# A change to a kernel

A Trainium2 kernel in raw Bass. Each change is traced through the code before it is run; then its result is given, and at the end why.

## The inputs

From the reference program:

~~~python
D_MODEL = 1024
BATCH = 1
SEQ = 256
DEPTH = 1
EPS = 1e-6
GRID_W = 64
D_MIX = D_MODEL
GLA_HEADS = 4
GLA_DK = 64
GLA_DV = 128
GLA_KEY_WIDTH = GLA_HEADS * GLA_DK
GLA_WIDTH = GLA_HEADS * GLA_DV
GLA_GATE_RANK = 16
GLA_GATE_NORM = 16.0
GLA_CHUNK = 64
ATT_HEADS = 8
ATT_KV_HEADS = 2
ATT_HEAD_DIM = 64
ATT_WIDTH = ATT_HEADS * ATT_HEAD_DIM
ATT_KV_WIDTH = ATT_KV_HEADS * ATT_HEAD_DIM
Q_BLOCK = 128
ROPE_THETA = 10000.0
N_GROUPS = 8
EXPERTS_PER_GROUP = 8
N_EXPERTS = N_GROUPS * EXPERTS_PER_GROUP
TOP_K = 2
D_EXPERT = 512
MOE_BLOCK = 128
IN_SIZES = (GLA_KEY_WIDTH, GLA_KEY_WIDTH, GLA_WIDTH, GLA_WIDTH,
            GLA_GATE_RANK, GLA_GATE_RANK,
            ATT_WIDTH, ATT_KV_WIDTH, ATT_KV_WIDTH)
D_IN = 2336
N_MEM = 256
NORM_EPS = 1e-6
NEG_INF = -1e30
MIX_WIDTH = D_MODEL
MOBA_WIDTH = MIX_WIDTH // 2
RET_WIDTH = MIX_WIDTH - MOBA_WIDTH
MOBA_HEAD_DIM = 64
MOBA_HEADS = MOBA_WIDTH // MOBA_HEAD_DIM
MOBA_BLOCK = 256
MOBA_TOPK = 3
MOBA_Q_BLOCK = 32
def setup_inputs(seed=0):
    out = dict(first_inputs(seed))
    for name, value in second_inputs(seed + 1).items():
        if name != "x":
            out[name + "_2"] = value
    return out
def setup_inputs(seed=0):
    import zlib
    import numpy as np
    out = dict(_drawn_inputs(seed))
    spreads = {}
    factors = {'gla_up_fwd_bias': 2.936,
     'gla_out_gain': 3.78,
     'q_norm_gain': 2.859,
     'k_norm_gain': 2.768,
     'b_group': 4.863,
     'b_expert': 5.897,
     'att_out_gain': 4.025,
     'norm2_gain': 2.816}
    for name, (base, spread) in spreads.items():
        noise = np.random.default_rng([zlib.crc32(name.encode()), seed]).standard_normal(out[name].shape)
        drawn = base * np.exp(spread * noise) if base else spread * noise
        out[name] = __import__('jax').numpy.asarray(drawn.astype(out[name].dtype))
    for name, factor in factors.items():
        out[name] = (out[name] * factor).astype(out[name].dtype)
    return out
~~~

## The kernel

This version passes the check below. Parts that the changes do not touch are left out, as marked.

~~~python
from contextlib import ExitStack
import numpy as np
import concourse.bass as bass
from concourse import mybir
F32 = mybir.dt.float32
I32 = mybir.dt.int32
ALU = mybir.AluOpType
ACT = mybir.ActivationFunctionType
AX = mybir.AxisListType
P = 128
SEQ, D = 256, 1024
TT = SEQ // P
KD = D // P
EPS = 1e-6
GLA_H, GLA_DK, GLA_DV, GLA_CHUNK, GLA_RANK = 4, 64, 128, 64, 16
GATE_NORM = 16.0
GQA_H, GQA_KV, HD = 8, 2, 64
NG, EPG, NE, F_EXP = 8, 8, 64, 512
# ... lines 19 to 24 left out
POST_SLOTS = (2, 3, 4, 5, 0)
# ... lines 26 to 37 left out
RING, SLOT = 6, 4096
TOK = 32
BATCH = 4
NB = NE // BATCH
MAX_ROUNDS = SEQ // TOK
# ... lines 43 to 46 left out
PRE_UNITS = 8
FAR = 4096.0
GQA_PAIRS = [(0, 2), (1, 3), (4, 6), (5, 7)]
MOE_UNITS = [(part, q) for q in range(BATCH) for part in ("gate", "up", "down")]
assert len(MOE_UNITS) == 2 * RING
def shape_constants():
# ... lines 53 to 56 left out
    half = GLA_CHUNK // 2
# ... lines 58 to 61 left out
    cols = {
# ... lines 63 to 68 left out
        "rounds": np.tile(TOK * np.arange(1, MAX_ROUNDS), (P, 1)),
# ... lines 70 to 83 left out
    at, n = {}, 0
    for name, a in cols.items():
        at[name] = (n, n + a.shape[1])
# ... lines 87 to 110 left out
def build(nc, t_in, consts, out):
    c1_at, c2_at = consts["c1_at"], consts["c2_at"]
    with ExitStack() as ctx:
# ... lines 114 to 116 left out
        for signal, stages in (
# ... lines 118 to 124 left out
            for group in stages.split():
                names = group.split("+")
                for i, stage in enumerate(names):
# ... lines 128 to 152 left out
        def S(name):
            name = counted.get(name, (name,))[0]
            if name not in sems:
                sems[name] = ctx.enter_context(nc.semaphore(name))
            return sems[name]
        def at(name, value):
            _, base, stride = counted.get(name, (name, 0, 1))
            return S(name), base + stride * value
# ... lines 161 to 167 left out
        big = sb("big", 6144)
# ... lines 169 to 175 left out
        stat = sb("stat", 128)
# ... lines 177 to 183 left out
        ident = C1("ident")
        bank = [ctx.enter_context(nc.psum_tensor(f"bank{i}", [P, 512], F32)) for i in range(8)]
# ... lines 186 to 190 left out
        proj = big[:, 0:TT * D_IN].rearrange("p (t c) -> p t c", t=TT)
# ... lines 192 to 205 left out
        small = big[:, TT * D_IN:6144]
# ... lines 207 to 219 left out
        negmax = stat[:, 64:80]
        esum = stat[:, 80:96]
        ersum = stat[:, 96:112]
        cut_at = [0]
        def cut(n):
            cut_at[0] += n
            return big[:, cut_at[0] - n:cut_at[0]]
        w_route = aux[:, 6144:6144 + KD * 72].rearrange("p (k e) -> p k e", k=KD)
        b_route = aux[:, 6720:6792]
        y_batch = cut(D)
        temps_at = [0]
        def temp(n):
            temps_at[0] += n
            return y_batch[:, temps_at[0] - n:temps_at[0]]
        logits = temp(2 * 72).rearrange("p (t e) -> p t e", t=TT)
        rt = [temp(128).rearrange("p (t e) -> p t e", t=TT) for _ in range(3)]
        r8 = [temp(16).rearrange("p (t e) -> p t e", t=TT) for _ in range(6)]
        rg = [temp(16).rearrange("p (t e) -> p t e", t=TT) for _ in range(4)]
        rs = [temp(TT) for _ in range(12)]
        picked = cut(2 * NE).rearrange("p (t e) -> p t e", t=TT)
        gate_of = cut(2 * NE).rearrange("p (t e) -> p t e", t=TT)
        place = cut(TT * (NE + BATCH)).rearrange("p (t e) -> p t e", t=TT)
# ... lines 242 to 252 stand in the diff
        proj2 = big[:, :].rearrange("p (t c) -> p t c", t=TT)
        xn_flat = xn[:, :, :].rearrange("p t d -> p (t d)")
        c_kT = aux[:, 4096:6144].rearrange("p (k s) -> p k s", k=KD)
        c_v = aux[:, 0:2048].rearrange("p (t d) -> p t d", t=TT)
        mem = row_gain
        cv_weights = [aux[:, k * D:(k + 1) * D] for k in range(4)] + [xT_[:, 0:D], xT_[:, D:2 * D], mix_[:, 0:D], mix_[:, D:2 * D]]
        CV_COLS = CK_COLS = D // NB
# ... lines 260 to 266 left out
        in2_scale = stat[:, 112:114]
# ... lines 268 to 285 left out
        c_qT = big[:, 0:2048].rearrange("p (k s) -> p k s", k=KD)
        ffT = big[:, 0:KF * SEQ].rearrange("p (k s) -> p k s", k=KF)
# ... lines 288 to 290 left out
        down_V, down_Q, down_R = row_gain[:, 1, 0:512], row_gain[:, 1, 512:1024], big[:, 5632:6144]
# ... lines 292 to 295 left out
        P4_PARTS = [(DOWN_BANK["P4"], slice(0, 256)), (bank[7], slice(256, 512))]
        LAST_PARTS = [slice(512, 1024), slice(0, 256), slice(256, 512)]
# ... lines 298 to 308 left out
        for u, c in enumerate(IN2_UNITS):
# ... lines 310 to 322 left out
        for n, kn in enumerate(DOWN_UNITS):
# ... lines 324 to 339 left out
        def down_parts(n):
# ... lines 341 to 343 left out
            rows = [down_S[n][:, P * h * i:P * h * (i + 1)].rearrange("p (k s) -> p k s", k=h) for i in range(4)]
            act_rows = [[ffT[:, 4 * n + h * j:4 * n + h * (j + 1), t * P:(t + 1) * P] for j in range(2)] for t in range(TT)]
            return w, sums, rows, act_rows
# ... lines 347 to 356 left out
        def _(sp):
            for t in range(TT):
                sp.dma_start(x[:, t, :], x_rows[:, t, :]).then_inc(S(f"x_in{t}"), 16)
            for g, (c, n) in enumerate(IN_UNITS):
                src = chunks(t_in["w_in"][0])[:, :, c:c + n]
                dst = slot(g)[:, 0:KD * n].rearrange("p (k c) -> p k c", k=KD)
                if g == 0:
                    sp.dma_start(dst[:, 0:4, :], src[:, 0:4, :]).then_inc(S("w1_first"), 16)
                    sp.dma_start(dst[:, 4:8, :], src[:, 4:8, :]).then_inc(S("w1_in0"), 16)
                else:
                    sp.dma_start(dst, src).then_inc(S(f"w1_in{g}"), 16)
# ... lines 368 to 372 left out
            def moe_load(u, expert):
                part, _ = MOE_UNITS[u]
                w = t_in["w_" + part][0, expert].rearrange("e (p k) c -> p (e k c)", p=P)
                sp.dma_start(slot(PRE_UNITS + u), w).then_inc(S(f"moe_in{u % RING}"), 16)
            def last_load(expert):
                w = t_in["w_down"][0, expert].rearrange("e (p k) c -> p (e k c)", p=P)
                dst, h = slot(PRE_UNITS + 2 * RING - 1), SLOT // 2
                sp.dma_start(dst[:, 0:h], w[:, 0:h]).then_inc(S(f"moe_in{RING - 1}"), 16)
                sp.dma_start(dst[:, h:], w[:, h:]).then_inc(S("moe_half"), 16)
            def moe_slot_free(u, done):
                part, q = MOE_UNITS[u - RING]
                n = done + q + 1 if u >= RING else done - BATCH + q + 1
                sp.wait_ge(*at({"gate": "moe_g", "up": "moe_gu", "down": "moe_d"}[part], n))
            def experts_of(b, u):
                return bass.ds(b * BATCH + MOE_UNITS[u][1], 1)
            rows = chunks(t_in["w_ckv_2"][0])
            def resident(dst, k, n, c, signal):
                sp.dma_start(dst.rearrange("p (k c) -> p k c", k=n), rows[:, k:k + n, c:c + D]).then_inc(S(signal), 16)
# ... lines 391 to 429 left out
            rounds = sp.value_load(rounds_i[0:1, 0:1], min_val=1, max_val=MAX_ROUNDS)
# ... lines 431 to 438 left out
            for u, (src, view, signal, value) in enumerate(post):
                if u < POST_RING:
                    part, q = MOE_UNITS[RING + (POST_SLOTS[u] - G2) % RING]
                    sp.wait_ge(S("moe_d" if part == "down" else "moe_gu"), rounds * NE + (q + 2 - BATCH))
                else:
                    sp.wait_ge(*at(post[u - POST_RING][2], post[u - POST_RING][3]))
                dst = view(post_slot(u))
                if isinstance(src, tuple):
                    for w in range(2):
                        sp.dma_start(dst[:, :, w, :], src[w]).then_inc(S(f"w2_in{u % POST_RING}"), 16)
                else:
                    h = src.shape[1] // 2
                    sp.dma_start(dst[:, 0:h, :], src[:, 0:h, :]).then_inc(S(f"w2_in{u % POST_RING}"), 16)
                    sp.dma_start(dst[:, h:, :], src[:, h:, :]).then_inc(S(f"w2_in{u % POST_RING}"), 16)
# ... lines 453 to 457 left out
        def _(pool):
            def load(dst, src, name):
                pool.dma_start(dst, src).then_inc(S(name), 16)
# ... lines 461 to 474 left out
            def rstd(name, n, width, col, ready):
                pool.wait_ge(*at(f"{name}_ss", ready))
                pool.tensor_scalar(stat[:, col:col + n], stat[:, col:col + n], 1.0 / width, EPS, ALU.mult,
                                   ALU.add).then_inc(S("pool_chain"), 1)
# ... lines 479 to 542 left out
            pool.tensor_tensor(stat[:, 117:118], stat[:, 114:115], stat[:, 115:116], ALU.add).then_inc(S("pool_chain"), 1)
            pool.wait_ge(*at("pool_chain", pool_chain[0] + 1))
            pool.tensor_scalar(stat[:, 117:118], stat[:, 117:118], 1.0, EPS, ALU.mult, ALU.add).then_inc(S("pool_chain"), 1)
            pool.wait_ge(*at("pool_chain", pool_chain[0] + 2))
            pool.wait_ge(*at("last_ss", 3))
            pool.tensor_tensor(stat[:, 116:117], stat[:, 116:117], stat[:, 117:118], ALU.add).then_inc(S("pool_chain"), 1)
            pool.wait_ge(*at("pool_chain", pool_chain[0] + 3))
            pool.tensor_tensor(stat[:, 57:58], stat[:, 116:117], C1("neghalf", 0, 1), ALU.pow).then_inc(S("of_rstd"), 1)
        @block.tensor
        def _(pe):
# ... lines 553 to 596 left out
            def cross_attention(lag):
# ... lines 598 to 607 left out
                def turn(n):
# ... lines 609 to 655 left out
            for t in range(TT):
                pe.wait_ge(*at(f"x_in{t}", 16))
                transposes("n1", x, t, 4 + 2 * t)
                if t == 0:
                    pe.wait_ge(*at("firstgain_in", 16))
                    pe.transpose(bank[3][:, 0:KD], gain_rows[0:KD, :], ident[0:KD, 0:KD]).then_inc(S("colgain_tp"), 1)
# ... lines 662 to 668 left out
            pe.transpose(bank[7][:, 0:7 * KD], gain_rows, ident[0:7 * KD, 0:7 * KD]).then_inc(S("colgain_tp"), 1)
# ... lines 670 to 868 left out
            def gather(it, half):
                pe.wait_ge(*at("moe_sel", it + 1))
                for k in range(4 * half, 4 * half + 4):
                    for t in range(TT):
                        i = pe.matmul(bank[2 + half][:, (k % 4) * P:(k % 4 + 1) * P], xn[:, t, k * P:(k + 1) * P],
                                      sel[:, t, :], start=(t == 0), stop=(t == TT - 1))
                i.then_inc(S("moe_xg_mm"), 1)
            for half in range(2):
                gather(0, half)
            pe.wait_ge(*at("rounds_ready", 1))
            rounds = pe.value_load(rounds_i[0:1, 0:1], min_val=1, max_val=MAX_ROUNDS)
            with pe.Fori(0, rounds) as c, pe.Fori(0, NB) as b:
                it = c * NB + b
                def arrive(part, q):
                    u = MOE_UNITS.index((part, q))
                    pe.wait_ge(*at(f"moe_in{u % RING}", it * 32 + 16 * (u // RING + 1)))
                def hidden(part, q, dst, signal):
                    arrive(part, q)
                    w = slot(PRE_UNITS + MOE_UNITS.index((part, q))).rearrange("p (k c) -> p k c", k=KD)
                    for k in range(KD):
                        if (part, q, k) == ("gate", 0, 4):
                            pe.wait_ge(*at("moe_xg_v", it + 1))
                        for j in range(4):
                            i = pe.matmul(dst[TOK * j:TOK * (j + 1), 0:P], xg[:, k, TOK * q:TOK * (q + 1)],
                                          w[:, k, j * P:(j + 1) * P], start=(k == 0), stop=(k == KD - 1),
                                          tile_position=(0, TOK * j))
                    i.then_inc(S(signal), 1)
                def memory_rows(q):
                    t, keys = q % 2, q // 2
                    weights, n, c = (ck_weights, CK_COLS, P + t * CK_COLS) if keys else (cv_weights, CV_COLS, t * CV_COLS)
                    if q == 0:
                        pe.wait_ge(*at("cvw_in", 48))
                        pe.wait_ge(*at("moe_v_ev", it + 1))
# ... lines 902 to 906 left out
                def down(q):
                    arrive("down", q)
                    w = slot(PRE_UNITS + MOE_UNITS.index(("down", q))).rearrange("p (k c) -> p k c", k=4)
                    pe.wait_ge(*at("moe_hT", it * BATCH + q + 1))
                    if q >= 2:
                        pe.wait_ge(*at("moe_y_a", it * (2 * BATCH) + 2 * q - 2))
                        pe.wait_ge(*at("moe_y_v", it * (2 * BATCH) + 2 * q - 2))
                    for k in range(4):
                        if (q, k) == (BATCH - 1, 2):
                            pe.wait_ge(*at("moe_half", it * 16 + 16))
                        for m in range(4):
                            i = pe.matmul(bank[6 + q % 2][TOK * m:TOK * (m + 1), 0:SEQ],
# ... lines 919 to 956 stand in the diff
                post_wait(pe, g)
                linear(name, T, lhsT, u, unit_of(g))
            def out_linear(name, T, g, next_T):
                for t in range(TT):
                    wait_T(T, t)
                    for u in range(2):
                        if t == 0:
                            post_wait(pe, g + u)
# ... lines 965 to 971 stand in the diff
                    post_wait(pe, u)
                    w = unit_of(u)
                    for t in range(TT):
                        if u == 0:
                            wait_T("pm", t)
                        else:
# ... lines 978 to 989 left out
            pe.wait_ge(S("moe_v_ev"), rounds * NB + 1)
            for part, steps in enumerate((11, 11)):
                if part == 1:
                    pe.wait_ge(*at("ck_ev", 2))
                for half in range(2):
                    for j in range(2):
                        for t in range(TT):
                            i = pe.transpose(bank[6 + half][:, j * SEQ + t * P:j * SEQ + (t + 1) * P],
                                             moe_k[:, t, (4 * part + 2 * half + j) * P:(4 * part + 2 * half + j + 1) * P], ident)
# ... lines 999 to 1001 left out
            for w, c0 in enumerate((C_MQ, C_MK)):
                for r in range(4):
                    for t in range(TT):
                        i = pe.transpose(bank[2 + 2 * w + r // 2][:, (r % 2) * SEQ + t * P:(r % 2) * SEQ + (t + 1) * P],
                                         proj2[:, t, c0 + r * P:c0 + (r + 1) * P], ident)
# ... lines 1007 to 1022 left out
            def moba_turn(n):
# ... lines 1024 to 1026 left out
                for c in range(4):
                    i = pe.transpose(bank[4][:, c * P:(c + 1) * P], m_probs[:, n % 2, c * P:(c + 1) * P], ident)
# ... lines 1029 to 1046 left out
            def mix2_transposes(t):
                pe.wait_ge(*at("mix2_n", t + 1))
                for k in range(4):
                    i = pe.transpose(bank[4 + 2 * t + k // 2][:, (k % 2) * P:(k % 2 + 1) * P], mix[:, t, 512 + k * P:512 + (k + 1) * P], ident)
# ... lines 1051 to 1070 left out
            for n in range(8):
# ... lines 1072 to 1079 left out
                if n == 5:
                    pe.wait_ge(*at("rope", 2))
                    for w, c0 in enumerate((C_RQ, C_RK)):
                        for r in range(2):
                            for t in range(TT):
                                i = pe.transpose(bank[6 + w][:, r * SEQ + t * P:r * SEQ + (t + 1) * P],
                                                 proj2[:, t, c0 + r * P:c0 + (r + 1) * P], ident)
# ... lines 1087 to 1103 left out
            for t in range(TT):
                pe.wait_ge(*at(f"in2_ev{t}", 6))
                pe.wait_ge(*at("moba_o", t + 1))
                for u in range(2):
# ... lines 1108 to 1111 left out
                    product("out2", xT, u, t, unit_of(6 + u), third=(lambda: transposes("pc", xn, 0)) if (t, u) == (1, 1) else None,
                            rows=mix2_rows)
# ... lines 1114 to 1212 left out
            for part in range(2):
                down_product(4, "P4", part, part + 1)
                down_product(5, "P4", part, part + 1).then_inc(S("down_fin"), 1)
        @block.scalar
        def _(act):
# ... lines 1218 to 1227 left out
            def square(name, src, col, junk, t):
                A(junk[:, t, :], src[:, t, :], ACT.Square, accum_out=stat[:, col + t:col + t + 1]
                  ).then_inc(S(f"{name}_ss"), 1)
            def evac_T(name, gain=None, dst=xT, tiles=range(TT), b0=(4, 6)):
                for t in tiles:
                    act.wait_ge(*at(f"{name}_tp", t + 1))
                    src = bank[b0[t]]
                    if gain is None:
                        i = A(dst[:, 0:4, t * P:(t + 1) * P], src[:, :].rearrange("p (k s) -> p k s", k=4), ACT.Copy)
                    else:
                        for k in range(4):
                            i = A(dst[:, k, t * P:(t + 1) * P], src[:, k * P:(k + 1) * P], ACT.Copy,
# ... lines 1240 to 1244 left out
            for r, name in enumerate(("g_pre_mix_2", "g_mem_2", "g_pre_cross_2", "g_pre_ffn_2",
# ... lines 1246 to 1253 left out
            def in_evac(u):
                c, n = IN_UNITS[u]
                act.wait_ge(*at("in_mm", 2 * u + 1))
                A(proj[:, 0, c:c + n], bank[0][:, 0:n], ACT.Copy, scale=stat[:, 0:1]).then_inc(S("in_ev0"), 1)
# ... lines 1258 to 1287 left out
            A(gqT[:, :, :].rearrange("p r s -> p (r s)"), bank[5][:, :], ACT.Copy, scale=GLA_DK ** -0.5
              ).then_inc(S("gqkT"), 1)
            act.wait_ge(*at("gqa_tp", 1))
            for r in range(2):
                A(gqa_qT[:, 2 * r:2 * r + 2, :].rearrange("p r s -> p (r s)"), bank[2 + r][:, :], ACT.Copy,
                  scale=HD ** -0.5).then_inc(S("gqa_T"), 1)
            def gqa_exp(n):
# ... lines 1295 to 1297 left out
                for j, h in enumerate(GQA_PAIRS[n % 4]):
# ... lines 1299 to 1302 left out
            def gla_copies(t):
                act.wait_ge(*at("gla_o", t + 1))
                for odd in range(2):
                    src = bank[6 + odd][:, 0:2 * P].rearrange("p (r d) -> p r d", r=2)
                    for dst, f, name in ((o_gla[:, t, :], ACT.Copy, "gla_oc"), (gate_tmp[:, 1, t, :], ACT.Square, "gla_sq")):
                        A(dst.rearrange("p (r o d) -> p r o d", r=2, o=2)[:, :, odd, :], src, f).then_inc(S(name), 1)
# ... lines 1309 to 1329 left out
            for t in range(TT):
# ... lines 1331 to 1334 left out
                A(xn[:, t, :].rearrange("p (k q) -> p q k", k=KD), x[:, t, :].rearrange("p (q k) -> p q k", k=KD), ACT.Copy,
                  scale=stat[:, 4 + t:5 + t]).then_inc(S("n2_n"), 1)
# ... lines 1337 to 1341 left out
            def gathered(it):
                act.wait_ge(*at("moe_xg_mm", it * 2 + 1))
                for k in range(4):
                    i = A(xg[:, k, :], bank[2][:, k * P:(k + 1) * P], ACT.Copy, scale=moe_gain[:, k:k + 1])
                i.then_inc(S("moe_xg_a"), 1)
            gathered(0)
            act.wait_ge(*at("rounds_ready", 1))
            rounds = act.value_load(rounds_i[0:1, 0:1], min_val=1, max_val=MAX_ROUNDS)
# ... lines 1350 to 1356 stand in the diff
                    homes = [(home, kept.rearrange("p (t c) -> p t c", t=TT)) for home, kept in homes]
                    if q == 2:
                        act.wait_ge(*at("cvw_in", 48))
                        act.wait_ge(*at("ckw_in", 96))
                        for home, kept in homes:
                            A(kept, home, ACT.Copy)
                    act.wait_ge(*at("moe_g", it * BATCH + q + 1))
                    A(eg[:, q % 2, :], bank[q % 2][:, 0:P], ACT.Silu).then_inc(S("moe_e"), 1)
                    if q == BATCH - 1:
# ... lines 1366 to 1372 stand in the diff
                        for home, kept in homes:
# ... lines 1374 to 1380 stand in the diff
                for u in range(n):
                    act.wait_ge(*at(f"{name}_mm", 2 * u + 1))
                    A(dst_of(u), bank_of(u), ACT.Copy, scale=scale).then_inc(S(f"{name}_ev0"), 1)
            def two_chunks(dst, j):
                return dst[:, 2 * j:2 * j + 2, :].rearrange("p k s -> p (k s)")
            squares("pm", x, 38, mix, lambda t: act.wait_ge(*at("x_final", t + 1)))
            def in2_evac(u):
# ... lines 1388 to 1390 left out
                A(proj2[:, 0, IN2_UNITS[u]:IN2_UNITS[u] + 512], bank[0][:, :], ACT.Copy, scale=in2_scale[:, 0:1]).then_inc(S("in2_ev0"), 1)
            def moba_exp(n):
# ... lines 1393 to 1395 left out
                for j, h in enumerate(heads):
# ... lines 1397 to 1401 left out
            for n in range(4):
                act.wait_ge(*at("k_tp", 1 + n // 2))
                A(c_kT[:, 2 * n:2 * n + 2, :].rearrange("p k s -> p (k s)"), bank[6 + n % 2][:, :], ACT.Copy
                  ).then_inc(S("ck_ev"), 1)
            in2_evac(1)
            for r in range(2):
                act.wait_ge(*at("m_tp", r + 1))
                A(two_chunks(m_qT, r), bank[2 + r][:, :], ACT.Copy, scale=HD ** -0.5).then_inc(S("m_T"), 1)
# ... lines 1410 to 1417 left out
            A(two_chunks(r_qT, 0), bank[6][:, :], ACT.Copy).then_inc(S("r_T"), 1)
            in2_evac(5)
            for t in range(TT):
                act.wait_ge(*at("ret_o", t + 1))
                A(r_square[:, t, :], bank[6 + t][:, :], ACT.Square).then_inc(S("ret_sq"), 1)
                A(ret_o[:, t, :], bank[6 + t][:, :], ACT.Copy).then_inc(S("ret_oc"), 1)
# ... lines 1424 to 1427 left out
            for t in range(TT):
                gate(t)
                act.wait_ge(*at("mix2_tp", t + 1))
                A(xT[:, 4:6, t * P:(t + 1) * P], bank[4 + 2 * t][:, 0:2 * P].rearrange("p (k s) -> p k s", k=2), ACT.Copy
                  ).then_inc(S("mix2_Ta"), 1)
            def y_half(name, t):
                for u in range(2):
                    act.wait_ge(*at(f"{name}_mm", 2 * u + t + 1 if name == "down" else 2 * t + u + 1))
                    A(y[:, t, 512 * u:512 * (u + 1)], bank_y(name, u, t)[:, :], ACT.Copy).then_inc(S(f"{name}_ev{t}"), 1)
# ... lines 1437 to 1450 left out
            def cross_evac(t):
                act.wait_ge(*at("cross_pv", CROSS_H * t + 2))
                A(xT[:, 0:4, t * P:(t + 1) * P], cross_bank(t, 0)[:, :].rearrange("p (k s) -> p k s", k=4), ACT.Copy
# ... lines 1454 to 1471 left out
            def gate_up_turned(i):
                j = 2 * (GU_FIRST + i)
                act.wait_ge(*at("gs_tp", i + 1))
                A(ffT[:, j:j + 2, :].rearrange("p k s -> p (k s)"), bank[7][:, :], ACT.Copy).then_inc(S("ff_h"), 2)
            act.wait_ge(*at("ff_h", 4))
            for i in range(GU_SEVEN):
# ... lines 1478 to 1481 left out
                A(p1, gate_up_bank(i, 0), ACT.Copy).then_inc(S("gs_act"), 1)
# ... lines 1483 to 1487 left out
                A(p7, gate_up_bank(i, 2), ACT.Copy).then_inc(S("gs_act"), 1)
# ... lines 1489 to 1491 left out
                A(p5, gate_up_bank(i, 3), ACT.Copy).then_inc(S("gs_act"), 1)
# ... lines 1493 to 1495 left out
            A(down_p1, DOWN_BANK["P1"][:, :], ACT.Copy).then_inc(S("down_p1"), 1)
            y_square("down", "of", 56, 0)
            for n, c in enumerate(LAST_PARTS):
                act.wait_ge(*at("down_ev1", n + 1))
                A(xn[:, 1, c], y[:, 1, c], ACT.Square, scale=D ** -0.5, accum_out=stat[:, 114 + n:115 + n]).then_inc(S("last_ss"), 1)
        @block.vector
        def _(dve):
# ... lines 1503 to 1509 left out
            def scaled(name, src, col, gain=None, dst=xn, signal=None, tiles=range(TT)):
                for t in tiles:
                    dve.wait_ge(*at(f"{name}_rstd", t + 1))
                    r = stat[:, col + t:col + t + 1]
                    if gain is None:
                        i = V.tensor_scalar(dst[:, t, :], src[:, t, :], r, None, ALU.mult)
# ... lines 1516 to 1569 left out
            link(V.tensor_tensor(qk, qk, gqa_tmp, ALU.add))
            dve.wait_ge(*at("gqa_rstd", 1))
            r = stat[:, 16:16 + TT * NH].rearrange("p (t h) -> p t h", t=TT).unsqueeze(3).to_broadcast([P, TT, NH, HD])
# ... lines 1573 to 1580 left out
            def gla_keys(i4):
                di, r = i4 // 2, i4 % 2
                dve.wait_ge(*at("sum_exp", i4 + 1))
                last = slice(63, 128, 64) if di == 0 else slice(0, 128, 64)
# ... lines 1585 to 1594 left out
            def gla_states(di):
                dve.wait_ge(*at("gla_kv", di + 1))
                for n in range(3):
                    ch = n if di == 0 else 3 - n
                    for i4 in (2 * di, 2 * di + 1):
                        if n == 0:
                            i = V.tensor_copy(state[:, i4, 0, :], kv_of(i4, ch))
                        else:
                            i = V.scalar_tensor_tensor(state[:, i4, n, :], state[:, i4, n - 1, :],
                                                       chunk_decay[:, i4, ch:ch + 1], kv_of(i4, ch),
                                                       ALU.mult, ALU.add)
# ... lines 1606 to 1626 left out
            def gla_squares_sum(t):
                dve.wait_ge(*at("gla_sq", 2 * (t + 1)))
                V.tensor_reduce(stat[:, 8 + 4 * t:12 + 4 * t], gate_tmp[:, 1, t, :].rearrange("p (h d) -> p h d", h=GLA_H),
                                AX.X, ALU.add).then_inc(S("gla_ss"), 1)
            def gla_norm(t):
                dve.wait_ge(*at("gla_rstd", t + 1))
                og = o_gla[:, t, :].rearrange("p (h d) -> p h d", h=GLA_H)
                link(V.tensor_tensor(og, og, stat[:, 8 + 4 * t:12 + 4 * t].unsqueeze(2).to_broadcast([P, GLA_H, GLA_DV]), ALU.mult))
                link(V.tensor_tensor(og, og, gla_gain.unsqueeze(1).to_broadcast([P, GLA_H, GLA_DV]), ALU.mult))
            def mix_tile(t):
                dve.wait_ge(*at("att_rstd", t + 1))
                V.scalar_tensor_tensor(mix[:, t, 512:1024], o_att[:, t, :], stat[:, 2 + t:3 + t], att_gain, ALU.mult, ALU.mult)
# ... lines 1639 to 1688 left out
            def add_out(name, t, u):
                xs = x[:, t, 512 * u:512 * (u + 1)]
                dve.wait_ge(*at(f"{name}_mm", 2 * t + u + 1))
                V.tensor_tensor(xs, xs, bank[(2 * u + t) % 4][:, :], ALU.add).then_inc(S(f"{name}_ev{t}"), 1)
            add_out("out", 0, 0)
            add_out("out", 0, 1)
            add_out("out", 1, 0)
# ... lines 1696 to 1702 stand in the diff
            V.memset(stat[:, 124:125], 0.0).then_inc(S("moe_v_ev"), 1)
            V.memset(stat[:, 126:127], 0.0).then_inc(S("moe_half"), 16 * (NB - 1))
            V.memset(first_round, 1.0)
            V.tensor_copy(slots_now, C1("slot"))
            lg, le = logits[:, :, 0:NG], logits[:, :, NG:]
            def over(v, n):
                return v.unsqueeze(2).to_broadcast([P, TT, n])
            def pick(t):
                dve.wait_ge(*at("route_mm", t + 1))
                dve.wait_ge(*at("n2_rstd", t + 1))
                link(V.scalar_tensor_tensor(logits[:, t, :], bank[t][:, 0:72], stat[:, 4 + t:5 + t], b_route, ALU.mult, ALU.add))
# ... lines 1714 to 1721 left out
                link(V.tensor_reduce(r8[0][:, t, :], own_group.rearrange("p g e -> p e g"), AX.X, ALU.add))
# ... lines 1723 to 1728 left out
                link(V.tensor_reduce(r8[3][:, t, :], above, AX.X, ALU.add))
# ... lines 1730 to 1735 left out
            link(V.tensor_scalar(rt[0], picked, FAR, -FAR, ALU.mult, ALU.add))
            V.tensor_tensor(rg[0], lg, over(rs[0], NG), ALU.subtract).then_inc(S("route_d"), 1)
            for t in range(TT):
                dve.wait_ge(*at("place_mm", t + 1))
                i = V.tensor_tensor(place[:, t, 0:NE], bank[2 + t][:, 0:NE], rt[0][:, t, :], ALU.add)
            link(i)
            def select(b):
                for t in range(TT):
                    i = V.tensor_tensor(sel[:, t, :].rearrange("p (q j) -> p q j", q=BATCH),
                                        slots_now.unsqueeze(1).to_broadcast([P, BATCH, TOK]),
                                        place[:, t, b].unsqueeze(2).to_broadcast([P, BATCH, TOK]), ALU.is_equal)
                i.then_inc(S("moe_sel"), 1)
            select(slice(0, BATCH))
            V.tensor_scalar(place[:, :, NE:], place[:, :, 0:BATCH], -float(TOK), None, ALU.add)
# ... lines 1750 to 1754 left out
            link(V.tensor_scalar(rounds_f[0:1, 0:7], C1("rounds")[0:1, :], rs[2][0:1, 0:1], 1.0, ALU.is_lt, ALU.add,
# ... lines 1756 to 1758 left out
            V.tensor_reduce(rs[3], rg[1], AX.X, ALU.add)
            dve.wait_ge(*at("route_e", 2))
            link(V.tensor_tensor(r8[1], r8[4], r8[5], ALU.mult))
            link(V.tensor_reduce(rs[4], r8[1], AX.X, ALU.add))
# ... lines 1763 to 1765 left out
            rounds = dve.value_load(rounds_i[0:1, 0:1], min_val=1, max_val=MAX_ROUNDS)
            def gathered(it):
                dve.wait_ge(*at("moe_xg_mm", it * 2 + 2))
                V.tensor_tensor(xg[:, 4:8, :], bank[3][:, :].rearrange("p (k s) -> p k s", k=4),
                                moe_gain[:, 4:8].unsqueeze(2).to_broadcast([P, 4, P]), ALU.mult).then_inc(S("moe_xg_v"), 1)
            gathered(0)
            dve.wait_ge(*at("gates", 1))
# ... lines 1773 to 1778 stand in the diff
                            sel_gate[:, t, :].rearrange("p (q j) -> p q j", q=BATCH),
                            sel[:, t, :].rearrange("p (q j) -> p q j", q=BATCH),
                            gate_of[:, t, bass.ds(b * BATCH, BATCH)].unsqueeze(2).to_broadcast([P, BATCH, TOK]),
                            ALU.mult)
                    i.then_inc(S("moe_selg"), 1)
                    dve.wait_ge(*at("moe_xg_mm", it * 2 + 2))
                    dve.wait_ge(*at("moe_selg", it + 1))
                    select(bass.ds(b * BATCH + BATCH, BATCH))
                    for q in range(BATCH):
                        dve.wait_ge(*at("moe_e", it * BATCH + q + 1))
                        dve.wait_ge(*at("moe_gu", it * BATCH + q + 1))
                        V.tensor_tensor(hx[:, q % 2, :, :].rearrange("p j f -> p f j"),
                                        eg[:, q % 2, :].rearrange("p (f j) -> p f j", j=4),
                                        bank[5][:, 0:P].rearrange("p (f j) -> p f j", j=4),
                                        ALU.mult).then_inc(S("moe_h"), 1)
                        dve.wait_ge(*at("moe_h", it * BATCH + q + 1))
                        V.transpose(hT[:, q % 2, :], hx[:, q % 2, :, :].rearrange("p j f -> p (j f)")
# ... lines 1796 to 1817 stand in the diff
                for u in range(n):
                    dve.wait_ge(*at(f"{name}_mm", 2 * u + 2))
                    if scale is None:
                        i = V.tensor_copy(dst_of(u), bank_of(u))
                    else:
                        i = V.tensor_scalar(dst_of(u), bank_of(u), scale, None, ALU.mult)
                    i.then_inc(S(f"{name}_ev1"), 1)
            def two_chunks(dst, j):
                return dst[:, 2 * j:2 * j + 2, :].rearrange("p k s -> p (k s)")
# ... lines 1827 to 1835 left out
            def rope(c0, nh, hw, name):
# ... lines 1837 to 1841 left out
                for n, (a, b) in enumerate(((lo, cos), (hi, sin), (hi, cos), (lo, sin))):
# ... lines 1843 to 1845 left out
                V.tensor_tensor(hi, tmp[2], tmp[3], ALU.add).then_inc(S("rope"), 1)
            def moba_max(n):
# ... lines 1848 to 1853 left out
                link(V.tensor_tensor(p, bank[2 + n % 2][:, :].rearrange("p (j s) -> p j s", s=w),
                                     C2("causal", 2 * P - w, 2 * P).unsqueeze(1).to_broadcast([P, len(heads), w]), ALU.add))
                V.tensor_reduce(negmax[:, c:c + 2 * len(heads) - 1:2], p, AX.X, ALU.max, negate=True
                                ).then_inc(S("moba_nm"), 1)
            def moba_scale(n):
                t, heads = MOBA_GROUPS[n]
                w, c = (t + 1) * P, MOBA_H * t + heads[0]
                c = slice(c, c + 2 * len(heads) - 1, 2)
                dve.wait_ge(*at("moba_exp", n + 1))
                link(V.reciprocal(ersum[:, c], esum[:, c]))
                for j, h in enumerate(heads):
# ... lines 1865 to 1925 left out
            for t in range(TT):
                dve.wait_ge(*at("ret_sq", t + 1))
                V.tensor_reduce(stat[:, 40 + RET_H * t:40 + RET_H * (t + 1)],
                                r_square[:, t, :].rearrange("p (h d) -> p h d", h=RET_H), AX.X, ALU.add).then_inc(S("ret_ss"), 1)
            for t in range(TT):
# ... lines 1931 to 1937 left out
                link(V.tensor_tensor(ro, ro, stat[:, 40 + RET_H * t:40 + RET_H * (t + 1)].unsqueeze(2)
# ... lines 1939 to 1950 left out
            def add_normed(of, col, signal, t, parts=1):
                dve.wait_ge(*at(f"{of}_rstd", t + 1))
                for n in range(parts):
                    c = slice(n * D // parts, (n + 1) * D // parts)
                    V.scalar_tensor_tensor(x[:, t, c], y_gained[:, c], stat[:, col + t:col + t + 1], x[:, t, c],
                                           ALU.mult, ALU.add).then_inc(S(signal), 1)
# ... lines 1957 to 2045 left out
            for i in range(GU_SEVEN):
# ... lines 2047 to 2074 left out
                V.tensor_tensor(c12, p1, gate_up_bank(i, 3), ALU.add).then_inc(S("gs_dve"), 1)
# ... lines 2076 to 2129 left out
~~~

## The check

Each version is built for the chip and then run in the instruction-level simulator with its race detector on. The run must end, and the outputs must be finite and agree with the reference within bounds. A version can fail by a data race, a semaphore race, a deadlock, NaN or inf, wrong values, a read of memory that it has not written, or a refusal by the build. The simulator fills memory that was never written with NaN and refuses most reads of bytes that still belong to an earlier tile.

## Change 1, to the kernel above

~~~diff
--- before.py
+++ after.py
@@ -242,11 +242,14 @@
         slots_now = cut(TOK)
         rounds_f = cut(8)
         sel = cut(2 * P).rearrange("p (t s) -> p t s", t=TT)
-        sel_gate = cut(2 * P).rearrange("p (t s) -> p t s", t=TT)
-        sel_gateT = cut(2 * P)
+        sel_T = cut(4 * P)
+        sel_gate = sel_T[:, 0:2 * P].rearrange("p (t s) -> p t s", t=TT)
+        sel_lastT = sel_T[:, 0:2 * P]
+        sel_gateT = sel_T[:, 2 * P:4 * P]
         xg = cut(KD * P).rearrange("p (k s) -> p k s", k=KD)
         eg = cut(2 * P).rearrange("p (i c) -> p i c", i=2)
         hx = cut(2 * P).rearrange("p (i j f) -> p i j f", i=2, j=4)
+        y_last = big[:, cut_at[0] - 3 * P:cut_at[0] - P]
         hT = cut(2 * P).rearrange("p (i c) -> p i c", i=2)
         ck_rows = big[:, cut_at[0]:cut_at[0] + 2 * D]
         assert cut_at[0] + 2 * D <= 6144
@@ -919,38 +922,60 @@
                                           hT[:, q % 2, TOK * k:TOK * (k + 1)], w[:, k, SEQ * m:SEQ * (m + 1)],
                                           start=(k == 0), stop=(k == 3), tile_position=(0, TOK * m))
                     i.then_inc(S("moe_d"), 1)
+                def combine_three(n, dst):
+                    t, half = n // 2, n % 2
+                    pe.matmul(dst[:, :], sel_gateT[0:3 * TOK, t * P:(t + 1) * P],
+                              y_batch[0:3 * TOK, half * 512:(half + 1) * 512], start=True, stop=True
+                              ).then_inc(S("moe_cmb"), 1)
                 pe.wait_ge(*at("moe_xg_a", it + 1))
                 for q in range(BATCH):
                     if q < 2:
-                        pe.wait_ge(*at("moe_xadd", it * 4 + 1 + q))
+                        pe.wait_ge(*at("moe_xadd", it * 8 + 5 + q))
                     hidden("gate", q, bank[q % 2], "moe_g")
                     if q == 0:
                         pe.wait_ge(*at("moe_selg", it + 1))
                         for t in range(TT):
-                            i = pe.transpose(bank[5][:, t * P:(t + 1) * P], sel_gate[:, t, :], ident)
+                            pe.transpose(bank[5][:, SEQ + t * P:SEQ + (t + 1) * P], sel_gate[:, t, :], ident)
+                            for m in range(4):
+                                i = pe.matmul(bank[5][TOK * m:TOK * (m + 1), t * P:(t + 1) * P], sel_gate[:, t, 3 * TOK:4 * TOK],
+                                              ident, start=True, stop=True, tile_position=(0, TOK * m))
                         i.then_inc(S("moe_selT_tp"), 1)
                         pe.wait_ge(*at("moe_selT", it + 1))
                     if q == 2:
                         memory_rows(2)
+                    if q == 1:
+                        pe.wait_ge(*at("moe_xadd", it * 8 + 8))
+                        gather(it + 1, 0)
                     if q == 3:
-                        pe.wait_ge(*at("moe_xadd", it * 4 + 4))
-                        gather(it + 1, 0)
+                        pe.wait_ge(*at("moe_y_a", it * (2 * BATCH) + 2 * q))
+                        pe.wait_ge(*at("moe_y_v", it * (2 * BATCH) + 2 * q))
+                        combine_three(0, bank[0])
+                        combine_three(1, bank[6])
                     hidden("up", q, bank[5], "moe_gu")
                     if q < 2:
                         memory_rows(q)
                     if q == 2:
                         memory_rows(3)
+                        gather(it + 1, 1)
                     if q == 3:
-                        gather(it + 1, 1)
+                        pe.wait_ge(*at("moe_xadd", it * 8 + 9))
+                        combine_three(2, bank[0])
+                        pe.wait_ge(*at("moe_xadd", it * 8 + 10))
+                        combine_three(3, bank[6])
                     down(q)
-                for n in range(4):
-                    t, half = n // 2, n % 2
-                    if n < 2:
-                        pe.wait_ge(*at("moe_y_a", it * (2 * BATCH) + 2 * BATCH - 1 + half))
-                        pe.wait_ge(*at("moe_y_v", it * (2 * BATCH) + 2 * BATCH - 1 + half))
-                    pe.matmul(bank[n][:, :], sel_gateT[:, t * P:(t + 1) * P],
-                              y_batch[:, half * 512:(half + 1) * 512], start=True, stop=True
-                              ).then_inc(S("moe_cmb"), 1)
+                pe.wait_ge(*at("moe_y_a", it * (2 * BATCH) + 2 * BATCH))
+                pe.wait_ge(*at("moe_y_v", it * (2 * BATCH) + 2 * BATCH))
+                pe.wait_ge(*at("moe_xadd", it * 8 + 11))
+                pe.wait_ge(*at("moe_xg_a", it + 2))
+                pe.wait_ge(*at("moe_xg_v", it + 2))
+                for turn in range(2):
+                    for n, m in enumerate((0, 2, 1, 3) if turn == 0 else (1, 3, 0, 2)):
+                        rows = slice(TOK * m, TOK * (m + 1))
+                        i = pe.matmul(bank[n][:, SEQ * (m % 2):SEQ * (m % 2 + 1)],
+                                      sel_lastT[rows, (n // 2) * P:(n // 2 + 1) * P], y_last[rows, :],
+                                      start=True, stop=True, tile_position=(TOK * m, 0))
+                        if turn == 1:
+                            i.then_inc(S("moe_cmb"), 1)
             def unit_of(g):
                 return post_slot(g).rearrange("p (k c) -> p k c", k=KD)
             def post_linear(name, T, lhsT, u, g):
@@ -965,7 +990,7 @@
                         product(name, xT, u, t, unit_of(g + u),
                                 third=(lambda: transposes(next_T, xn, 0)) if (t, u) == (1, 1) else None)
             for t in range(TT):
-                pe.wait_ge(S("moe_xadd"), rounds * (4 * NB) + 2 + 2 * t)
+                pe.wait_ge(S("moe_xadd"), rounds * (8 * NB) + 6 + 2 * t)
                 transposes("pm", x, t, 4 + 2 * t)
             def in2_products():
                 for u in range(6):
@@ -1350,7 +1375,7 @@
             with act.Fori(0, rounds) as c, act.Fori(0, NB) as b:
                 it = c * NB + b
                 act.wait_ge(*at("moe_selT_tp", it + 1))
-                A(sel_gateT, bank[5][:, 0:SEQ], ACT.Copy).then_inc(S("moe_selT"), 1)
+                A(sel_T, bank[5][:, 0:2 * SEQ], ACT.Copy).then_inc(S("moe_selT"), 1)
                 for q in range(BATCH):
                     rows_at = bass.ds(b * CV_COLS, CV_COLS)
                     homes = [(moe_v[:, :, rows_at], kept_v), (moe_k[:, :, rows_at], kept_k)]
@@ -1366,7 +1391,9 @@
                         act.wait_ge(*at("moe_gu", it * BATCH + BATCH))
                         gathered(it + 1)
                     act.wait_ge(*at("moe_d", it * BATCH + q + 1))
-                    for m in (0, 2):
+                    if q == BATCH - 1:
+                        A(y_last[:, 0:P], bank[7][:, 0:P], ACT.Copy).then_inc(S("moe_y_a"), 2)
+                    for m in (0, 2) if q < BATCH - 1 else ():
                         A(y_batch[TOK * q:TOK * (q + 1), SEQ * m:SEQ * (m + 1)],
                           bank[6 + q % 2][TOK * m:TOK * (m + 1), 0:SEQ], ACT.Copy).then_inc(S("moe_y_a"), 1)
                     if q == BATCH - 1:
@@ -1374,7 +1401,7 @@
                             i = A(home, kept, ACT.Copy)
                         i.then_inc(S("moe_v_ev"), 1)
             for t in range(TT):
-                act.wait_ge(S("moe_xadd"), rounds * (4 * NB) + 2 + 2 * t)
+                act.wait_ge(S("moe_xadd"), rounds * (8 * NB) + 6 + 2 * t)
                 square("fin", x, 6, mix, t)
                 evac_T("pm", 1, tiles=(t,))
             def evac_even(name, n, dst_of, bank_of, scale=1.0):
@@ -1696,7 +1723,7 @@
             evac_T("n2", 5, tiles=(0,), b0=(4, 4))
             add_out("out", 1, 1)
             evac_T("n2", 5, tiles=(1,), b0=(4, 4))
-            V.memset(stat[:, 120:121], 0.0).then_inc(S("moe_xadd"), 4)
+            V.memset(stat[:, 120:121], 0.0).then_inc(S("moe_xadd"), 8)
             V.memset(stat[:, 122:123], 0.0).then_inc(S("moe_g"), 1)
             V.memset(stat[:, 125:126], 0.0).then_inc(S("moe_gu"), 1)
             V.memset(stat[:, 123:124], 0.0).then_inc(S("moe_d"), 1)
@@ -1773,6 +1800,12 @@
             with dve.Fori(0, rounds) as c:
                 with dve.Fori(0, NB) as b:
                     it = c * NB + b
+                    def add_part(n, part, k=0):
+                        xs = x[:, n // 2, (n % 2) * 512:(n % 2 + 1) * 512]
+                        dve.wait_ge(*at("moe_cmb", it * 8 + k + n + 1))
+                        if k:
+                            dve.wait_ge(*at("moe_xadd", it * 8 + 8 + n + 1))
+                        V.tensor_tensor(xs, xs, part[:, :], ALU.add).then_inc(S("moe_xadd"), 1)
                     dve.wait_ge(*at("moe_sel", it + 1))
                     for t in range(TT):
                         i = V.tensor_tensor(
@@ -1796,22 +1829,25 @@
                                     ).then_inc(S("moe_hT"), 1)
                         if q == BATCH - 1:
                             gathered(it + 1)
+                            add_part(2, bank[0])
+                            add_part(3, bank[6])
                         dve.wait_ge(*at("moe_d", it * BATCH + q + 1))
-                        for m in (1, 3):
+                        if q == BATCH - 1:
+                            V.tensor_copy(y_last[:, P:2 * P], bank[7][:, P:2 * P]).then_inc(S("moe_y_v"), 2)
+                        for m in (1, 3) if q < BATCH - 1 else ():
                             V.tensor_copy(y_batch[TOK * q:TOK * (q + 1), SEQ * m:SEQ * (m + 1)],
                                           bank[6 + q % 2][TOK * m:TOK * (m + 1), 0:SEQ]).then_inc(S("moe_y_v"), 1)
                         if q == 2:
                             for n, kept in enumerate((kept_v, kept_k)):
                                 V.copy_predicated(kept, first_round.bitcast(I32), bank[4][:, n * P:(n + 1) * P])
+                            add_part(0, bank[0])
+                            add_part(1, bank[6])
                     for n in range(4):
-                        t, half = n // 2, n % 2
-                        xs = x[:, t, half * 512:(half + 1) * 512]
-                        dve.wait_ge(*at("moe_cmb", it * 4 + n + 1))
-                        V.tensor_tensor(xs, xs, bank[n][:, :], ALU.add).then_inc(S("moe_xadd"), 1)
+                        add_part(n, bank[n], 4)
                 V.memset(first_round, 0.0)
                 V.tensor_scalar(slots_now, slots_now, float(TOK), None, ALU.add).then_inc(S("moe_round"), 1)
                 dve.wait_ge(*at("moe_round", c + 1))
-            dve.wait_ge(*at("moe_xadd", rounds * (4 * NB) + 4))
+            dve.wait_ge(*at("moe_xadd", rounds * (8 * NB) + 8))
             V.memset(stat[:, 121:122], 0.0).then_inc(S("moe_x"), 1)
             dve.wait_ge(*at("finalgain_in", 16))
             def evac_odd(name, n, dst_of, bank_of, scale=None):
~~~

### Trace

1. Hunks in order.
 - Buffers: `sel_T = cut(4 * P)` holds `sel_lastT` in columns 0:256, aliased with `sel_gate`, and `sel_gateT` in 256:512. `y_last` is a view of `big` over `cut_at[0] - 3P : cut_at[0] - P`, with no space of its own.
 - PE: `combine_three` (K = 96, banks 0 and 6), extra matmuls into bank 5, `gather` moved to q = 1 and q = 2, a two-turn combine of the last expert into banks 0 to 3, and new `moe_xadd` values.
 - PE and ACT after the loop: `rounds * (8 * NB) + 6 + 2 * t`.
 - ACT: copies 512 columns of bank 5, and for q = 3 copies `bank[7][:, 0:P]` to `y_last`.
 - DVE: the `moe_xadd` seed becomes 8, `add_part` is new, and for q = 3 it copies `bank[7][:, P:2 * P]`.

2. Space. The old `sel_gate` and `sel_gateT` took 2P + 2P, and `sel_T` takes 4P. Later offsets stay and `ck_rows` does not move.

3. What does `y_last` cover? The cuts just before it are `eg` (2P) and `hx` (2P), so `y_last[:, 0:P]` is `eg[:, 1, :]` and `y_last[:, P:2P]` is `hx[:, 0]`. At q = 3 ACT overwrites `eg[:, 1]`, which DVE reads for its q = 3 product. ACT first waits for `moe_d` at it*4+4, and `down(3)` waits for `moe_hT` it*4+4, which follows that product. `hx[:, 0]` was last read by the q = 2 transpose, whose `moe_hT` PE had seen before `down(2)`. In the next trip, `eg[:, 1]` is written after `moe_g` for q = 1, and `hx[:, 0]` after `moe_gu` for q = 0. Both come from PE matmuls behind the combine, and the Trainium skill's TensorE page states that matmuls complete in program order. The alias holds.

4. The `sel_gate` / `sel_lastT` alias. ACT writes `sel_T` after `moe_selT_tp`, attached to the last of PE's reads of `sel_gate`. DVE rewrites `sel_gate` in the next trip after `add_part(3, bank[3], 4)` waited for `moe_cmb` it*8+8, the last turn-1 matmul. Turn-0 matmuls precede it on PE. Ordered.

5. Values in bank 5. The transposes fill columns 256:512. `sel_gate[:, t, 96:128]` (K = 128, M = 32) times `ident` gives [32, 128] on each quadrant m at columns t*128, so `sel_lastT` is four copies of expert 3's rows. Each `start=True` clears bits only, and nothing here accumulates. ACT reads [128, 512], fully written, and `moe_selT` guards the next write by `hidden("up", 0)`.

6. Last combine. `down(3)` puts output columns 256m..256m+255 on partitions 32m of bank 7. For n = 0..3 turn 0 uses m = 0, 2, 1, 3 and turn 1 uses m = 1, 3, 0, 2. n = 0 gets m 0 and 1, n = 1 gets 2 and 3, n = 2 gets 1 and 0, n = 3 gets 3 and 2. The output half is `m % 2`, matching `x` columns (n % 2)*512 + 256*(m % 2). Values agree.

7. Do two row tiles meet in one bank? Bank 0 takes row tile 0 in turn 0 and row tile 32 in turn 1, with three matmuls between. The turn-1 matmul on row tile 32 comes behind turn 0's n = 2, which holds the same rows and started after n = 0. In-order completion makes n = 0 finish first. The other banks follow the same pattern, less firmly for bank 2: its turn-0 write on row tile 32 precedes turn 1's n = 2 on row tile 0 by three matmuls, with turn 1's n = 0 itself queued on row tile 32 between them. No overlap is evident.

8. `moe_xadd`, seed 8. Trip `it` runs from it*8+8 through +9..+12 (three-expert part) and +13..+16 (last expert), which is the next trip's start. The gate for q = 0 waits it*8+5, the previous trip's bank 0 add, and q = 1 waits +6 for bank 1. `gather(it + 1, 0)` waits +8, so banks 2 and 3 are drained. For the turns, +11 frees bank 0, the hT chain frees bank 1, and `moe_xg_a` and `moe_xg_v` at it+2 free banks 2 and 3. After the last trip, +6 and +8 cover tiles 0 and 1. `moe_cmb` gains 4 + 4 per trip, matching it*8.

9. Is there a cycle? At q = 3 PE issues combines 0 and 1 after `moe_y_a`/`moe_y_v` it*8+6 (three trips of 2). DVE adds them in its q = 2 body, then waits for `moe_gu`. PE does `up(3)`, waits +9 and +10, issues combines 2 and 3, then waits for `moe_hT`. DVE issues the transpose before `add_part(2)`. ACT's `gathered(it + 1)` needs `gather` from q = 1, already issued. No cycle. Bank 6 in combine 1 was emptied by the +6 waits, and combine 3 waits for +10.

10. Rows of `y_batch`: only 0:96 are written each trip and only 0:96 are read. The next trip's writes follow its own `moe_d`, behind the combines on PE.

11. Evacuation of bank 7 at q = 3. ACT runs `A(y_last[:, 0:P], bank[7][:, 0:P], ACT.Copy)` and DVE runs `V.tensor_copy(y_last[:, P:2 * P], bank[7][:, P:2 * P])`. Both wait for `moe_d` at it*4+4 only. Does anything order one behind the other? ACT's last waits before it are `moe_gu` and `moe_xg_mm`, and DVE's are `moe_cmb` +3 and +4, all signalled by PE before `down(3)`; neither waits for the other's `moe_y`. The removed form used m in (0, 2) on ACT and m in (1, 3) on DVE, which are different 32-partition quadrants. The new slices take all 128 partitions, so both engines are on the same bank and all four quadrants, in disjoint columns. The PSUM page of the Trainium skill says that ScalarE and VectorE reads of one bank and quadrant collide, read against read and at disjoint columns included, returning wrong data and an error. Both engines normally stand at this wait when `down(3)` ends, so they start together.

12. Other pairs: ACT reads bank 1 while DVE reads banks 0 and 6; bank 2 goes to ACT and bank 3 to DVE. The `counted` bases lie in lines left out, so renamed semaphores cannot be checked.

13. Forecast: counters, aliases and values hold. The one fault is the unordered ACT and DVE reads of bank 7 in the same quadrants, met in the first trip. It should be reported as a PSUM bank conflict. The doubt is whether the detector counts two reads.

Verdict before the run: it fails with a data race (chance of passing: 30 in 100).

### Result

The version failed with a data race.

~~~text
PsumBankConflict: PSUM bank conflict (core 0): DVE READ(bank7) and the earlier Activation READ(bank7) both use PSUM bank 7, partitions 0-31, and nothing orders them: the earlier instruction is Activation instruction #121 and engine DVE is only synchronized with Activation instructions through #116.
Prior Instruction I-3177 : ACT Activation out=[dt.float32@big_set+3376:[[6144, 128], [1, 128]]] in=[dt.float32@bank7_set:[[512, 128], [1, 128]], 0, 1, 0] func=ActivationFunctionType.Copy  update:S[moe_y_a]+=2
Current Instruction I-3905 : DVE TensorCopy out=[dt.float32@big_set+3504:[[6144, 128], [1, 128]]] in=[dt.float32@bank7_set+128:[[512, 128], [1, 128]]]  update:S[moe_y_v]+=2
~~~

## Trying a fix

Step 11 found this fault: Activation I-3177 reads columns 0:128 of bank 7 and DVE I-3905 columns 128:256, both over 128 partitions. DVE is synchronized only through #116, not #121. A repair can order them or split them by quadrants; splitting keeps both engines copying.

~~~diff
--- before.py
+++ after.py
@@ -1393,5 +1393,5 @@
                     act.wait_ge(*at("moe_d", it * BATCH + q + 1))
                     if q == BATCH - 1:
-                        A(y_last[:, 0:P], bank[7][:, 0:P], ACT.Copy).then_inc(S("moe_y_a"), 2)
+                        A(y_last[0:2 * TOK, :], bank[7][0:2 * TOK, 0:SEQ], ACT.Copy).then_inc(S("moe_y_a"), 2)
                     for m in (0, 2) if q < BATCH - 1 else ():
                         A(y_batch[TOK * q:TOK * (q + 1), SEQ * m:SEQ * (m + 1)],
@@ -1834,5 +1834,5 @@
                         dve.wait_ge(*at("moe_d", it * BATCH + q + 1))
                         if q == BATCH - 1:
-                            V.tensor_copy(y_last[:, P:2 * P], bank[7][:, P:2 * P]).then_inc(S("moe_y_v"), 2)
+                            V.tensor_copy(y_last[2 * TOK:4 * TOK, :], bank[7][2 * TOK:4 * TOK, 0:SEQ]).then_inc(S("moe_y_v"), 2)
                         for m in (1, 3) if q < BATCH - 1 else ():
                             V.tensor_copy(y_batch[TOK * q:TOK * (q + 1), SEQ * m:SEQ * (m + 1)],
~~~

ACT now reads partitions 0:64 and DVE 64:128, so no quadrant is shared, and every word of y_last is still written once. Counts and space stay. Each engine now also touches the other's aliased buffer, but moe_d behind moe_hT covers the old readers and the combine's waits cover the next writers. The first fault may hide one in the two-turn combine, where different row tiles write one bank; its turn order should hold. Passing is more likely than not. Chance of passing: 70 in 100.

The patched version failed with a data race.

~~~text
PsumBankConflict: PSUM bank conflict (core 0): PE WRITE(bank0) and the earlier PE WRITE(bank0) both use PSUM bank 0, partitions 0-31, and nothing orders them: the earlier instruction is PE instruction #816 and engine PE is only synchronized with PE instructions through #815. PSUM collision: two Tensor Engine matmuls from different row tiles (stationary operands at SBUF partitions 0 and 32, tiling mode 32x128) write the same PSUM bank quadrant (partitions 0-127 and 0-127) without ordering. The PE array runs different row tiles of one tiling mode concurrently; on trn2 this is NRT error 1004 (PSUM_COLLISION) at 4 or more fp32 columns per matmul and silently wrong sums at 1-2 columns. Order the two with a semaphore wait, or put them on different banks. (neuron-cc's scheduler fences such pairs, in a pass concourse does not run; Tile serializes the accesses to each PSUM bank.)
[cut]
~~~

### A second try, on top of the first

The bank 7 conflict is gone, so its cause and patch were right; a fault it hid now shows. The message names two PE writes of bank 0, stationary operands at partitions 0 and 32, tiling mode 32x128. They are turn 0's n = 0 with m = 0 and turn 1's n = 0 with m = 1. PE is synchronized through #815, and the earlier write is #816. The line enumerate((0, 2, 1, 3) if turn == 0 else (1, 3, 0, 2)) gives all four banks a second row tile, and step 7 relied on queue order alone. The text is cut at its end. A semaphore wait must part the turns. An increment of moe_cmb on turn 0's last matmul supplies it without a new semaphore. Each trip then counts 4 + 1 + 4 = 9, so add_part's stride becomes 9 and its late offset 5.

~~~diff
--- before.py
+++ after.py
@@ -975,6 +975,8 @@
                                       sel_lastT[rows, (n // 2) * P:(n // 2 + 1) * P], y_last[rows, :],
                                       start=True, stop=True, tile_position=(TOK * m, 0))
-                        if turn == 1:
+                        if turn == 1 or n == 3:
                             i.then_inc(S("moe_cmb"), 1)
+                    if turn == 0:
+                        pe.wait_ge(*at("moe_cmb", it * 9 + 5))
             def unit_of(g):
                 return post_slot(g).rearrange("p (k c) -> p k c", k=KD)
@@ -1803,5 +1805,5 @@
                     def add_part(n, part, k=0):
                         xs = x[:, n // 2, (n % 2) * 512:(n % 2 + 1) * 512]
-                        dve.wait_ge(*at("moe_cmb", it * 8 + k + n + 1))
+                        dve.wait_ge(*at("moe_cmb", it * 9 + k + n + 1))
                         if k:
                             dve.wait_ge(*at("moe_xadd", it * 8 + 8 + n + 1))
@@ -1844,5 +1846,5 @@
                             add_part(1, bank[6])
                     for n in range(4):
-                        add_part(n, bank[n], 4)
+                        add_part(n, bank[n], 5)
                 V.memset(first_round, 0.0)
                 V.tensor_scalar(slots_now, slots_now, float(TOK), None, ALU.add).then_inc(S("moe_round"), 1)
~~~

Turn 1 now starts only after turn 0's last matmul has signalled, and matmuls complete in order, so all four bank pairs are ordered. PE waits only for its own issued work, so no cycle arises. DVE waits for counts 1 to 4 and 6 to 9 of each trip, and moe_xadd keeps its stride of 8. The remaining risks are a left-out user of moe_cmb, which is unlikely since the change listed none, and a later fault still hidden. Chance of passing: 77 in 100.

The patched version passed the check.

The run confirms both repairs together, on no chip: split bank 7 reads, then `pe.wait_ge(*at("moe_cmb", it * 9 + 5))` between the turns. They cure the faults but give up overlap of turn 1 with turn 0. "A semaphore wait must part the turns" is too strong: different banks would do too. The first try's "its turn order should hold" proved false. The claim about left-out `moe_cmb` users was a guess.

## Why change 1 failed

The rule for the first fault comes from the PSUM skill page: two engines may not access one bank and 32-partition quadrant at once, reads against reads and disjoint columns included. Before the change ACT took m in (0, 2) and DVE m in (1, 3), which are different quadrants.

The second rule comes from the same page: TensorE writes from different row tiles of one tiling mode into one bank and quadrant collide, and software must order them. Step 7 inferred that a turn-1 matmul is held until the earlier write has landed, because another matmul on its row tile lies between. Queue order and in-order completion do not stop row tiles from overlapping. Before the change one K = 128 matmul per bank did each combine, so no second row tile wrote it.

A chip would be harmed whenever such accesses overlap: the page measured an error notification and wrong data for a ScalarE read with a VectorE read, and error 1004 for two row tiles at four or more fp32 columns. This kernel on a chip: not run.

The trace in hindsight. Step 11 decided the first fault and holds. Step 7 is wrong where it ends "No overlap is evident", and with it the claim in step 13 that bank 7 is "the one fault". Its "In-order completion makes n = 0 finish first" does not order the two writes: the TensorE page has matmuls on different row tiles start about 4 ns apart and run together. It also calls only bank 2 less firm, but bank 3 is placed the same way, with turn 0 on row tile 96, turn 1 on row tile 64 and no matmul on row tile 64 after the turn-0 write. The other counts hold for the failing version: `moe_xadd` runs it*8 + 9 to +16 and `moe_cmb` gains 8 a trip. In the patched version `moe_cmb` gains 9, and the late adds wait for it*9 + 6 to +9. Step 12 leaves the `counted` bases in left-out lines. The first message settles that the detector counts two reads, the second that it does not take queue order for order between row tiles.

To carry over. When a PSUM evacuation split between ScalarE and VectorE is recut from partition rows to columns, check that the two operands still lie in different 32-partition quadrants of the bank, or that a semaphore orders them, even if both only read. When a matmul is cut into row tiles, check that the writes of one tiling mode to each 32-partition quadrant of a bank come from one row tile, or that a semaphore wait or an explicit drain parts the writes.
